# A change to a kernel

A Trainium2 kernel in raw Bass. Each change is traced through the code before it is run; then its result is given, and at the end why.

## The inputs

From the reference program:

~~~python
D_MODEL = 1024
BATCH = 1
SEQ = 1024
DEPTH = 2
DEC_BATCH = 8
DEC_SEQ = 8
PAST_LEN = 2048
PAGE_SIZE = 128
CONV_DIM = D_MODEL // 4
CONV_GROUPS = 4
CONV_W = 3
HG_WIDTH = D_MODEL // 4
HG_HEADS = 4
HG_DK = HG_WIDTH // HG_HEADS
HG_DV = HG_WIDTH // HG_HEADS
HG_CHUNK = 64
ATT_WIDTH = D_MODEL // 2
HEAD_DIM = 64
N_HEADS = ATT_WIDTH // HEAD_DIM
N_KV = 4
KV_WIDTH = N_KV * HEAD_DIM
IDX_HEADS = 8
IDX_DIM = 32
TOPK_MAX = 256
Q_BLOCK = 128
MIX_WIDTH = CONV_DIM + HG_WIDTH + ATT_WIDTH
N_MEM = 256
X_HEADS = 4
X_HEAD_DIM = 128
X_WIDTH = X_HEADS * X_HEAD_DIM
D_FF = 4 * D_MODEL
ROPE_THETA = 10000.0
LN_EPS = 1e-5
DN_ALPHA = (2 * DEPTH) ** 0.25
DN_BETA = (8 * DEPTH) ** -0.25
SPLIT_SIZES = (CONV_DIM, CONV_DIM, CONV_DIM, HG_WIDTH, HG_WIDTH, HG_WIDTH, HG_WIDTH,
               ATT_WIDTH, KV_WIDTH, KV_WIDTH, IDX_HEADS * IDX_DIM, IDX_DIM, IDX_HEADS)
SPLIT_POINTS = tuple(int(s) for s in np.cumsum(SPLIT_SIZES)[:-1])
N_IN = sum(SPLIT_SIZES)
F32 = jnp.float32
~~~

The reference program's inputs, by name, type and shape:

~~~text
x_prompt: float32 [1, 1024, 1024]
x_sample: float32 [8, 8, 1024]
cache_k: float32 [2, 160, 128, 4, 64]
cache_v: float32 [2, 160, 128, 4, 64]
cache_kidx: float32 [2, 160, 128, 32]
state_hgrn: float32 [2, 8, 4, 64, 64]
state_conv: float32 [2, 8, 2, 256]
cache_mem_k: float32 [2, 8, 256, 4, 128]
cache_mem_v: float32 [2, 8, 256, 4, 128]
page_table: int32 [8, 16]
mem_prompt: float32 [1, 256, 1024]
w_in: float32 [2, 1024, 3112]
w_conv: float32 [2, 3, 256]
hg_lb_logits: float32 [2, 256]
hg_norm: float32 [2, 256]
w_out: float32 [2, 1024, 1024]
ln1_g: float32 [2, 1024]
ln1_b: float32 [2, 1024]
w_xq: float32 [2, 1024, 512]
w_xk: float32 [2, 1024, 512]
w_xv: float32 [2, 1024, 512]
w_xo: float32 [2, 512, 1024]
ln2_g: float32 [2, 1024]
ln2_b: float32 [2, 1024]
w_up: float32 [2, 1024, 4096]
w_down: float32 [2, 4096, 1024]
ln3_g: float32 [2, 1024]
ln3_b: float32 [2, 1024]
~~~

## The kernel

This version passes the check below. Parts that the changes do not touch are left out, as marked.

~~~python
from contextlib import ExitStack
import concourse.bass as bass
from concourse import mybir
F32 = mybir.dt.float32
F32R = mybir.dt.float32r
BF16 = mybir.dt.bfloat16
U8 = mybir.dt.uint8
I32 = mybir.dt.int32
ALU = mybir.AluOpType
ACT = mybir.ActivationFunctionType
AX = mybir.AxisListType.X
P = 128
D = 1024
DEPTH = 2
SEQ = 1024
DB, DT = 8, 8
NS = DB * DT
TOK = SEQ + NS
NT = SEQ // P + 1
KC = D // P
PAST, PAGE = 2048, 128
NPG = PAST // PAGE
NPHYS = DB * NPG * 5 // 4
TOPK = 256
HD, NKV, NH = 64, 4, 8
IH, ID = 8, 32
NMEM, XH, XD = 256, 4, 128
DFF = 4 * D
NIN = 3112
LS = PAST + NS
EPS = 1e-5
ALPHA = (2 * DEPTH) ** 0.25
NEG = -1e30
GONE = -3e38
PICKED = -2e38
# ... lines 36 to 56 left out
class Chain:
    def __init__(self, eng, sem):
        self.eng, self.sem, self.n = eng, sem, 0
    def mark(self, ins):
        self.n += 1
        ins.then_inc(self.sem, 1)
    def wait(self):
        self.eng.wait_ge(self.sem, self.n)
# ... lines 65 to 69 left out
def build(nc, i, o):
    ctx = ExitStack()
    with ctx:
# ... lines 73 to 77 left out
        par = ctx.enter_context(nc.sbuf_tensor("par", [P, NPAR], F32))
        small = ctx.enter_context(nc.sbuf_tensor("small", [P, 192], F32))
        pages = ctx.enter_context(nc.sbuf_tensor("pages", [1, DB * NPG], I32))
        ps = ctx.enter_context(nc.psum_tensor("ps", [P, 8 * 512], F32))
        sems, stacks, rest = [], [ctx], {}
        def sem(name):
            s = (stacks[-1]).enter_context(nc.semaphore(name))
            sems.append(s)
            return s
        def at(region, off, *dims):
            n = 1
            for x in dims:
                n *= x
            base = (OFF[region] if isinstance(region, str) else region) + off
            if base < NHEAD:
                v = ar[:, base:base + n]
            else:
                v = rest["f32"][:, base - NHEAD:base - NHEAD + n]
            if len(dims) == 2:
                v = v.rearrange("p (a b) -> p a b", a=dims[0])
            if len(dims) == 3:
                v = v.rearrange("p (a b c) -> p a b c", a=dims[0], b=dims[1])
            if len(dims) == 4:
                v = v.rearrange("p (a b c d) -> p a b c d", a=dims[0], b=dims[1], c=dims[2])
            return v
        def cs(name):
            return cst[:, CST[name][0]:CST[name][1]]
        def bank(n, w=512):
            return ps[:, n * 512:n * 512 + w]
        def tcol(t):
            return slice(t * P, t * P + rows(t))
        ident = cs("ident")
# ... lines 110 to 117 left out
        stat = small[:, 96:192]
        chd, cha, chp = sem("chain_dve"), sem("chain_act"), sem("chain_pool")
        s_c, s_cn, s_x0, s_lb = sem("const_in"), sem("const_narrow_in"), sem("x_in_y"), sem("lb_steps")
        with nc.Block() as block:
# ... lines 122 to 137 left out
                dve.tensor_copy(cst16[:, :], at("X", 0, NCST16))
                dve.tensor_copy(msk[:, :], at("X", NCST16, NMASK))
# ... lines 140 to 152 left out
            def _(act):
                act.wait_ge(s_lb, 17)
                act.wait_ge(chd, 2)
                act.activation(stat[:, 6:10], stat[:, 6:10], ACT.Exp).then_inc(s_lb, 1)
        def clear_all():
            with nc.Block() as block:
                @block.gpsimd
                def _(pool):
                    lo = min(s.num for s in sems)
                    hi = max(s.num for s in sems)
                    pool.sem_clear(range(lo, hi + 1))
        env = dict(nc=nc, i=i, o=o, at=at, cs=cs, bank=bank, tcol=tcol, ps=ps, sem=sem, ident=ident, ident16=ident16,
# ... lines 165 to 167 left out
        with nc.Fori(0, DEPTH) as layer:
            env["layer"] = layer
            with nc.sbuf_tensor("arena_rest", [P, NARENA - NHEAD], F32) as rest["f32"]:
# ... lines 171 to 179 left out
                half = ctx.enter_context(ExitStack())
# ... lines 181 to 183 left out
            with (nc.sbuf_tensor("ffn_raw", [P, FFN_RAW], F32) as rest["f32"],
                  nc.sbuf_tensor("ffn_parts", [P, FFN_PARTS], F32R) as env["parts"]):
                ffn_block(env)
            clear_all()
def chains(e, eng, which):
    c = Chain(eng, {"dve": e["chd"], "act": e["cha"], "pool": e["chp"]}[which])
    c.n = e["counts"][which]
# ... lines 191 to 202 stand in the diff
    jobs, off = [], 0
    for t in range(2, NT - 1):
        jobs.append((off, t, 0, (t + 1) * P))
        off += (t + 1) * P
    jobs += [(off, NT - 1, 0, 1024), (off + 1024, NT - 1, 1024, 1024), (off + 2048, NT - 1, 2048, NS)]
    return jobs, off
def index_block(e):
    nc, i, o, at, bank, tcol, sem, layer = (e[k] for k in ("nc", "i", "o", "at", "bank", "tcol", "sem", "layer"))
    ident, w_idx = e["ident"], e["w_idx"]
    X = at("X", 0, NT, D)
    XT = at("A", 0, KC, TOK)
    wb = at("W", 0, KC, 296)
    kitc = at("W", 4096, 2, PAST)
# ... lines 216 to 224 left out
    S = at("S", 0, 4224 + LS)
    jobs, _ = score_jobs()
    steps = [(j, h) for j in range(len(jobs)) for h in range(IH)]
    s_x = [sem(f"x_tiles{n}") for n in range(3)]
    s_w, s_kit, s_par, s_kid = (sem(n) for n in ("w_index", "cached_kidx", "params", "kidx_out"))
    s_tp, s_ta, s_td = sem("xt_done"), sem("xt_copied_act"), sem("xt_copied_dve")
    s_zp, s_zi, s_ro, s_qp, s_qk = (sem(n) for n in ("zidx_done", "zidx_copied", "roped", "qk_turned", "qk_copied"))
    s_qb, s_qz = sem("sample_q_spread"), sem("sample_q_zeroed")
    s_sp, s_sr, s_sd = sem("score_done"), sem("score_relu"), sem("score_added")
    with nc.Block() as block:
        @block.sync
        def _(sp):
# ... lines 237 to 240 left out
            sp.dma_start(X[0:NS, NT - 1, :], o["y_sample"].rearrange("b t d -> (b t) d")).then_inc(s_x[2], 16)
            sp.dma_start(wb, lay(i["w_in"], layer).rearrange("l (k p) n -> p (l k) n", p=P)[:, :, A_QI:NIN]
# ... lines 243 to 251 stand in the diff
            sp.dma_start(lay(o["kidx_sample"], layer).rearrange("l b t d -> (l b t) d"),
                         kio[0:NS, NT - 1, :]).then_inc(s_kid, 16)
            sp.wait_ge(s_kid, 32)
            sp.wait_ge(s_par, 16)
            sp.wait_ge(s_kit, 16 * DB * NPG)
        @block.tensor
        def _(pe):
# ... lines 259 to 293 left out
            for n, (j, h) in enumerate(steps):
                _, t, k0, w = jobs[j]
# ... lines 296 to 317 left out
        def _(act):
# ... lines 319 to 337 left out
            for n, (j, h) in enumerate(steps):
                _, t, k0, w = jobs[j]
# ... lines 340 to 349 left out
        def _(dve):
# ... lines 351 to 388 left out
            for n, (j, h) in enumerate(steps):
                off, t, k0, w = jobs[j]
# ... lines 391 to 413 left out
def mixer_block(e):
    nc, i, o, at, bank, tcol, sem, layer = (e[k] for k in ("nc", "i", "o", "at", "bank", "tcol", "sem", "layer"))
    ident, par, ps = e["ident"], e["par"], e["ps"]
# ... lines 417 to 419 left out
    kT = at("X", 4 * TOK, 2, TOK)
    V = at("X", 6 * TOK, NT, 256)
    S = at("S", 0, 4224 + LS)
    M16 = at("M", 0, 2304 + LS // 2).bitcast(BF16)
    CH, CB, CC, GQ = (at("C", n * 2 * TOK, 2, TOK) for n in range(4))
    GF, GG = CH, CC
    nU = 2 * (SEQ + 2)
    UP = at("U", 0, 2, SEQ + 2)
# ... lines 428 to 431 left out
    cst0 = par[:, 8:8 + 4 * DB].rearrange("p (c b j) -> p c b j", c=2, b=DB)
    s_wl = [sem(f"w_mix{n}") for n in range(2)]
# ... lines 434 to 443 stand in the diff
        "hg_zeroed", "hg_att", "hg_att_kept", "hg_k_turned", "hg_k_copied", "hg_update", "hg_state", "hg_o", "hg_o_copied"))
    s_vb, s_n1, s_n2, s_n3, s_n4 = (sem(n) for n in ("hg_v_spread", "hg_sq", "hg_sum", "hg_rs", "hg_norm"))
    BB = at("W", 0, 2, TOK)
    QT = at("W", 2 * TOK, 2, TOK)
    KH = at("W", 4 * TOK, 2, TOK)
# ... lines 449 to 456 stand in the diff
    KHT = at("M", 1792, 2, 256)
    lvl = lambda n: e["msk"][:, n * P:(n + 1) * P]
# ... lines 459 to 461 left out
    def products_until(g, n):
        c = 0
        for gg, (ta, tb) in enumerate(HG_GROUPS):
            for nn in range(8):
                for t in range(ta, tb):
                    c += not (t == NT - 1 and nn and LEVELS[nn - 1] >= DT)
                if (gg, nn) == (g, n):
                    return c
    with nc.Block() as block:
        @block.sync
        def _(sp):
            for n, (c0, w) in enumerate(WBLK):
                if n >= 2:
                    if n == 2:
                        sp.wait_ge(s_fp, 4)
                    if n == 3:
                        sp.wait_ge(s_fp, 8)
                    if n == 4:
                        sp.wait_ge(s_up, NT)
                    if n == 5:
                        sp.wait_ge(s_up, 2 * NT)
# ... lines 483 to 485 left out
                if n == 3:
# ... lines 487 to 491 left out
                    sp.dma_start(lay(o["v_prompt"], layer).rearrange("l b (t p) d -> p (l b t) d", p=P),
                                 V[:, 0:NT - 1, :]).then_inc(s_co, 16)
# ... lines 494 to 515 left out
        def _(pe):
# ... lines 517 to 567 left out
            def heads_att(t, lhs, rhs, c0):
                nonlocal na
                R = rows(t)
                if na >= 2:
                    pe.wait_ge(s_ad, na - 1)
                cols = slice(t * P - c0, t * P - c0 + R)
                for h in range(4):
                    c, hh = h // 2, h % 2
                    part = slice(64 * hh, 64 * hh + 64)
                    ins = pe.matmul(bank(2 * (na % 2) + hh)[0:R, c * P:c * P + R], lhs[part, c, cols],
                                    rhs[part, c, cols], start=True, stop=True)
                ins.then_inc(s_ap, 1)
                na += 1
# ... lines 581 to 631 left out
            for g, (ta, tb) in enumerate(HG_GROUPS):
                for n in range(8):
# ... lines 634 to 636 left out
                    else:
                        pe.wait_ge(s_kk, 1)
                        if g == 0:
                            pe.wait_ge(s_hz, 1)
                    for t in range(ta, tb):
# ... lines 642 to 648 stand in the diff
                if g == 0:
                    pe.wait_ge(s_qs, 1)
# ... lines 651 to 661 left out
        def _(act):
# ... lines 663 to 665 left out
            def feat():
                f = nf[0]
                nf[0] += 1
                act.wait_ge(s_fp, f + 1)
                if f == 8:
                    act.wait_ge(s_cu, 1)
                act.copy(dst[f // 2][:, f % 2, :], ps[:, (f % 2) * 1536:(f % 2) * 1536 + TOK]).then_inc(s_fe, 1)
            def turned(n, t, chunks):
                act.wait_ge(s_rp, n + 1)
                src = bank(n % 2, chunks * P).rearrange("p (c s) -> p c s", c=chunks)[:, :, 0:rows(t)]
                if chunks == 2:
                    act.copy(kT[:, :, tcol(t)], src).then_inc(s_re, 1)
                else:
                    act.mul(qT[:, :, tcol(t)], src, HD ** -0.5).then_inc(s_re, 1)
            for _ in range(8):
                feat()
            for n in range(2):
                for t in range(NT):
                    u, R = NT * n + t, rows(t)
                    act.wait_ge(s_up, u + 1)
                    if u >= 2:
                        act.wait_ge(s_rot, u - 1)
                    if n == 0:
                        act.copy(V[0:R, t, :], bank(6 + u % 2)[0:R, 256:512])
                        act.copy(zk[0:R, u % 2, 0:256], bank(6 + u % 2)[0:R, 0:256]).then_inc(s_ue, 1)
                    else:
                        act.copy(zk[0:R, u % 2, :], bank(6 + u % 2)[0:R, :]).then_inc(s_ue, 1)
                    if t >= 2:
                        turned(NT * n + t - 2, t - 2, 2 + 2 * n)
                for t in (NT - 2, NT - 1):
# ... lines 696 to 724 stand in the diff
                    if t >= 2:
                        act.wait_ge(s_pp, t - 1)
                    act.copy(KHT[0:R, t % 2, :], bank(4, 256)[0:R, :]).then_inc(s_ke, 1)
                    act.wait_ge(s_op, t + 1)
                    for hh in range(2):
                        part = slice(64 * hh, 64 * hh + 64)
                        ins = act.copy(YT[part, 2:4, tcol(t)],
                                       bank(5 + hh, 256)[part].rearrange("p (c s) -> p c s", c=2)[:, :, 0:R])
                    ins.then_inc(s_oe, 1)
            act.wait_ge(s_oe, NT)
            act.activation(QT, YT[:, 2:4, :], ACT.Square).then_inc(s_n1, 1)
            act.wait_ge(s_n2, 1)
            for n in range(2):
                ins = act.activation(E0[:, n, :], ps[:, n * 1536:n * 1536 + TOK], ACT.Identity,
                                     bias=e["eps_t"], scale=1.0 / HD)
                ch.mark(ins)
            ch.wait()
            ch(act.activation(KH, E0, ACT.Ln))
            act.activation(KH, KH, ACT.Exp, scale=-0.5).then_inc(s_n3, 1)
            keep(e, ch, "act")
        @block.gpsimd
        def _(pool):
# ... lines 747 to 750 left out
            pool.wait_ge(s_fe, 6)
# ... lines 752 to 756 left out
            pool.engine_nop().then_inc(s_cu, 1)
            def rotate(n, t, w):
# ... lines 759 to 779 left out
                else:
# ... lines 781 to 793 left out
                    pool.engine_nop().then_inc(s_rot, 1)
# ... lines 795 to 798 left out
            for c in range(2):
                for part in range(3):
                    a = 512 * part
                    if part < 2:
                        dst, src, n = CB[:, c, a:a + 512], lambda j: UP[:, c, a + j:a + j + 512], 512
                    else:
                        dst, src, n = (CB[:, c, SEQ:TOK].rearrange("p (b s) -> p b s", b=DB),
# ... lines 806 to 810 left out
                    ch(pool.tensor_scalar(a1, src(1), w0[:, 1, c:c + 1], None, ALU.mult))
                    ch(pool.tensor_tensor(a0, a0, a1, ALU.add))
                    ch(pool.tensor_scalar(a1, src(2), w0[:, 2, c:c + 1], None, ALU.mult))
# ... lines 814 to 827 stand in the diff
                ch.mark(pool.tensor_scalar(GF[:, c, :], GF[:, c, :], e["oml"][:, c:c + 1], e["lb"][:, c:c + 1],
                                           ALU.mult, ALU.add))
# ... lines 830 to 846 stand in the diff
                    m = LEVELS[n - 1]
                    ww = w if m < DT or g < 2 else 2 * P
# ... lines 849 to 855 stand in the diff
                        ch.mark(pool.tensor_tensor(out[c][:, :, 0, :], ref, b[c][:, :, 0, :], ALU.subtract))
                        ch.mark(pool.tensor_tensor(out[c][:, :, 1, :], b[c][:, :, 1, :], ref, ALU.subtract))
# ... lines 858 to 864 stand in the diff
                    ch.wait()
# ... lines 866 to 875 stand in the diff
                        mult(n)
            for h in range(4):
                if h == 0:
                    pool.wait_ge(s_hin, 16)
                else:
                    pool.wait_ge(s_pp, NT - 1 + h)
# ... lines 882 to 888 stand in the diff
            pool.wait_ge(s_n1, 1)
            pool.tensor_tensor(YT[:, 2:4, :], YT[:, 2:4, :], GG, ALU.mult).then_inc(s_n4, 1)
            keep(e, ch, "pool")
# ... lines 892 to 914 stand in the diff
            for x in sel[:5]:
# ... lines 916 to 929 stand in the diff
                for n in range(8):
                    m = LEVELS[n - 1] if n else 0
                    for t in range(ta, tb):
# ... lines 933 to 935 left out
                        dve.wait_ge(s_ap, na + 1)
                        if g and n == 0:
                            dve.wait_ge(s_op, t - 2)
                        src = ps[:, 1024 * (na % 2):1024 * (na % 2) + 1024].rearrange("p (b s) -> p b s", b=2)
                        out = att[:, slot(t), :].rearrange("p (b s) -> p b s", b=2)
                        for b in range(2):
                            ins = dve.copy_predicated(
                                out[0:R, b, :].rearrange("p (c s) -> p c s", c=2)[:, :, 0:R],
                                lvl(n)[0:R, 0:R].unsqueeze(1).broadcast_to([R, 2, R]),
# ... lines 945 to 954 stand in the diff
                        if t == 0:
                            dve.wait_ge(s_E, 1)
# ... lines 957 to 980 left out
            ch.wait()
            for c in range(2):
                ch(dve.tensor_tensor(QT[:, c, :], KH[:, c, :], E0[:, c, :], ALU.mult))
                ch(dve.scalar_tensor_tensor(QT[:, c, :], QT[:, c, :], -0.5, KH[:, c, :], ALU.mult, ALU.mult))
# ... lines 985 to 993 stand in the diff
    ident, ident16, ps = e["ident"], e["ident16"], e["ps"]
# ... lines 995 to 1008 stand in the diff
    s_zs, s_zm, s_ze, s_zn, s_zt, s_zp, s_zo = (sem(n) for n in (
        "ss_done", "ss_max", "ss_exp", "ss_scaled", "ss_turned", "ss_pv", "ss_out"))
    s_zt_copied = sem("ss_turned_copied")
    groups, by_step = [], {}
    for n in range(nsteps + 1):
        mine = []
        if n < nsteps:
            for j0 in range(0, n // NH + 1, 4):
                mine.append(("p", n, j0, min(4, n // NH + 1 - j0)))
        if n % NH == 0 and n:
            mine.append(("y", n // NH - 1, 0, 4))
# ... lines 1020 to 1029 stand in the diff
        eng.wait_ge(s_tg, q + 1)
        kind, n, j0, cnt = g
        if kind == "p":
            if n >= 2:
                eng.wait_ge(s_pv, n - 1)
            ins = copy(PT[:, n % 2, j0 * P:(j0 + cnt) * P], bank(4 + q % 2, cnt * P))
        else:
            ins = copy(YT[:, 4:8, tcol(n)], bank(4 + q % 2).rearrange("p (c s) -> p c s", c=4))
        ins.then_inc((s_ga, s_gd)[q % 2], 1)
    with nc.Block() as block:
# ... lines 1040 to 1052 stand in the diff
                t, h = divmod(n, NH)
                W = (t + 1) * P
                kv, g = divmod(h, 2)
# ... lines 1056 to 1067 left out
            for n in range(nsteps + 1):
                if n + 1 < nsteps:
                    scores(n + 1)
                for q, (kind, x, j0, cnt) in by_step[n]:
# ... lines 1072 to 1078 left out
                    else:
                        pe.wait_ge(s_on, x + 1)
# ... lines 1081 to 1084 left out
                if n < nsteps:
                    t, h = divmod(n, NH)
                    if h == 0 and t >= 2:
                        pe.wait_ge(s_on, t - 1)
                    for q, (kind, x, j0, cnt) in by_step[n]:
# ... lines 1090 to 1092 left out
                        for j in range(j0, j0 + cnt):
                            ins = pe.matmul(bank(6 + t % 2)[:, h * HD:(h + 1) * HD], PT[:, n % 2, j * P:(j + 1) * P],
                                            V[:, j, (h // 2) * HD:(h // 2 + 1) * HD],
# ... lines 1096 to 1107 stand in the diff
                    b = min(a + 512, LS)
                    pe.matmul(ps[:, a:b], e["spread"][0:NS, bp, :], M16[0:NS, 4608 + a:4608 + b],
                              start=True, stop=False, skip_group_check=True)
# ... lines 1111 to 1118 stand in the diff
                for g in range(5):
                    cnt = min(4, NPG + 1 - 4 * g)
                    if 5 * bp + g >= 2:
                        pe.wait_ge(s_zt_copied, 5 * bp + g - 1)
                    for k in range(cnt):
                        j = 4 * g + k
                        w = P if j < NPG else NS
                        ins = pe.transpose(bank(5 + (5 * bp + g) % 2)[0:w, k * P:(k + 1) * P],
                                           PS[:, j * P:j * P + w], ident)
# ... lines 1128 to 1145 stand in the diff
                W = (n // NH + 1) * P
                act.wait_ge(s_mx, n + 1)
                if n >= 2:
                    act.wait_ge(s_tg, max(q for q, g in by_step[n - 2] if g[0] == "p") + 1)
                if n % NH == 0 and n >= 2 * NH:
                    act.wait_ge(s_on, n // NH - 1)
# ... lines 1152 to 1162 left out
            for bp in range(DB // 2):
                act.wait_ge(s_zm, bp + 1)
                if bp:
                    act.wait_ge(s_zt, 5 * bp)
                act.activation(PS, ps[:, 0:LS], ACT.Exp, bias=NM[:, 0:1], accum_out=RS[:, 0:1]).then_inc(s_ze, 1)
                for g in range(5):
# ... lines 1169 to 1187 stand in the diff
                for pair in range(2):
                    for g in range(2):
# ... lines 1190 to 1192 left out
            ch.wait()
            dve.engine_nop().then_inc(s_qa, 1)
            def rowmax(n):
                W = (n // NH + 1) * P
# ... lines 1197 to 1202 left out
            for n in range(nsteps + 1):
                if n + 1 < nsteps:
                    rowmax(n + 1)
                if n and n % NH == 0:
# ... lines 1207 to 1214 left out
                    dve.tensor_tensor(yo[:, t % 2, :].rearrange("p (h d) -> p h d", h=NH),
                                      bank(6 + t % 2).rearrange("p (h d) -> p h d", h=NH),
                                      ri.unsqueeze(2).broadcast_to([P, NH, HD]), ALU.mult).then_inc(s_on, 1)
# ... lines 1218 to 1239 stand in the diff
class Norm:
    def __init__(self, e, name, X, lnt):
        self.e, self.X, self.g, self.b = e, X, lnt[:, 0:D], lnt[:, D:2 * D]
        sem = e["sem"]
# ... lines 1244 to 1248 left out
    def load(self, sp, n, layer):
        sp.dma_start(self.g, lay(self.e["i"]["ln"], layer)[:, n, :].broadcast_to([P, D])).then_inc(self.in_, 16)
        sp.dma_start(self.b, lay(self.e["i"]["ln"], layer)[:, n + 1, :].broadcast_to([P, D])).then_inc(self.in_, 16)
    def stats(self, ch, dve, t):
        R, k = rows(t), t % 2
# ... lines 1254 to 1256 left out
        ch.wait()
# ... lines 1258 to 1261 left out
        R, k = rows(t), t % 2
# ... lines 1263 to 1267 left out
        R, k = rows(t), t % 2
# ... lines 1269 to 1277 left out
        R = rows(t)
# ... lines 1279 to 1284 left out
def out_block(e):
    nc, i, o, at, bank, tcol, sem, layer = (e[k] for k in ("nc", "i", "o", "at", "bank", "tcol", "sem", "layer"))
    ident, ps = e["ident"], e["ps"]
    X, YT = at("X", 0, NT, D), at("A", 0, KC, TOK)
# ... lines 1289 to 1403 left out
def cross_block(e):
    nc, i, o, at, bank, tcol, sem, layer = (e[k] for k in ("nc", "i", "o", "at", "bank", "tcol", "sem", "layer"))
    ident, ps = e["ident"], e["ps"]
    X, HT = at("X", 0, NT, D), at("A", 0, KC, TOK)
# ... lines 1408 to 1410 left out
    r0 = 2048 + XH * TOK
# ... lines 1412 to 1618 left out
def ffn_block(e):
    nc, i, o, at, bank, tcol, sem, layer = (e[k] for k in ("nc", "i", "o", "at", "bank", "tcol", "sem", "layer"))
    ps = e["ps"]
    X, HT = at("X", 0, NT, D), at("A", 0, KC, TOK)
# ... lines 1623 to 1814 left out
    for n, half in ((64, 32), (32, 16)):
# ... lines 1816 to 1833 left out
    for bp in range(4):
# ... lines 1835 to 1848 left out
def kernel(**inputs):
# ... lines 1850 to 1856 left out
    par = np.concatenate([chunks(x["w_conv"]).reshape(DEPTH, P, 6), chunks(x["hg_norm"]).reshape(DEPTH, P, 2),
                          np.transpose(x["state_conv"].reshape(DEPTH, DB, 2, 2, P), (0, 4, 3, 1, 2)).reshape(DEPTH, P, 32)],
                         axis=2)
    arrays = {
        "x_prompt": x["x_prompt"], "x_sample": x["x_sample"],
# ... lines 1862 to 1869 stand in the diff
        "memT": x["mem_prompt"][0].T,
        "page_table": x["page_table"].reshape(1, DB * NPG),
# ... lines 1872 to 1878 left out
    ins = {k: nc.dram_tensor("in_" + k, v.shape, mybir.dt.from_np(v.dtype), kind="ExternalInput").ap()
           for k, v in arrays.items()}
# ... lines 1881 to 1886 left out
    kv = lambda a, b, s: a.reshape(DEPTH, b, s, NKV, HD)
# ... lines 1888 to 1891 left out
~~~

## The check

Each version is built for the chip and then run in the instruction-level simulator with its race detector on. The run must end, and the outputs must be finite and agree with the reference within bounds. A version can fail by a data race, a semaphore race, a deadlock, NaN or inf, wrong values, a read of memory that it has not written, or a refusal by the build. The simulator fills memory that was never written with NaN and refuses most reads of bytes that still belong to an earlier tile.

## Change 1, to the kernel above

~~~diff
--- before.py
+++ after.py
@@ -191,12 +191,31 @@
     return c
 def keep(e, c, which):
     e["counts"][which] = c.n
-def for_pages(eng, e, b, load):
-    with eng.Fori(0, NPG // 4) as q:
-        phys = [eng.value_load(e["pages"][0:1, bass.ds(b * NPG + q * 4 + k, 1)], min_val=0, max_val=NPHYS - 1)
-                for k in range(4)]
-        for k in range(4):
-            load(q * 4 + k, bass.ds(e["layer"] * NPHYS + phys[k], 1))
+def selections():
+    jobs, soff = score_jobs()
+    return [(off, w, P, t * (t + 1) // 2 * P) for off, t, _, w in jobs[:6]], (soff, LS, NS, 4608)
+def topk(e, dve, ch):
+    S, M16, top = e["at"]("S", 0, 4224 + LS), e["at"]("M", 0, 2304 + LS // 2).bitcast(BF16), e["stat"][:, 80:88]
+    s_k1, s_k2 = e["s_topk"]
+    def rounds(x, count):
+        off, w, R, _ = x
+        s = S[0:R, off:off + w]
+        for k in range(count):
+            dve.max(top[0:R], s).then_inc(s_k1, 1)
+            dve.wait_ge(s_k1, k + 1)
+            dve.match_replace(s, top[0:R], s, GONE).then_inc(s_k2, 1)
+            dve.wait_ge(s_k2, k + 1)
+        dve.sem_clear(s_k1)
+        dve.sem_clear(s_k2)
+    def mark_picked(x):
+        off, w, R, moff = x
+        ch(dve.tensor_scalar(M16[0:R, moff:moff + w], S[0:R, off:off + w], PICKED, NEG, ALU.is_gt, ALU.mult))
+    return rounds, mark_picked
+def for_pages(eng, e, first, load):
+    phys = [eng.value_load(e["pages"][0:1, first + k:first + k + 1], min_val=0, max_val=NPHYS - 1)
+            for k in range(NPG // 2)]
+    for k in range(NPG // 2):
+        load(k, bass.ds(e["layer"] * NPHYS + phys[k], 1))
 def lay(x, layer):
     return x[bass.ds(layer, 1)]
 def score_jobs():
@@ -243,9 +262,11 @@
                          ).then_inc(s_w, 16)
             sp.dma_start(e["par"][:, :], lay(i["params"], layer).rearrange("l p n -> (l p) n")).then_inc(s_par, 16)
             for b in range(DB):
-                for_pages(sp, e, b, lambda pg, page: sp.dma_start(
-                    kitc[32 * (b % 4):32 * (b % 4) + 32, b // 4, bass.ds(pg * PAGE, PAGE)],
-                    i["kidxT"][page].rearrange("n d s -> (n d) s")).then_inc(s_kit, 16))
+                for half in range(2):
+                    k0 = half * (PAST // 2)
+                    for_pages(sp, e, b * NPG + half * (NPG // 2), lambda pg, page: sp.dma_start(
+                        kitc[32 * (b % 4):32 * (b % 4) + 32, b // 4, k0 + pg * PAGE:k0 + (pg + 1) * PAGE],
+                        i["kidxT"][page].rearrange("n d s -> (n d) s")).then_inc(s_kit, 16))
             sp.wait_ge(s_ro, NT)
             sp.dma_start(lay(o["kidx_prompt"], layer).rearrange("l b (t p) d -> p (l b t) d", p=P),
                          kio[:, 0:NT - 1, :]).then_inc(s_kid, 16)
@@ -434,10 +455,10 @@
     s_fp, s_fe, s_up, s_ue, s_rp, s_re, s_rot = (sem(n) for n in (
         "feat_done", "feat_copied", "tok_done", "tok_copied", "rot_turned", "rot_copied", "rotated"))
     s_krd = [sem(f"k_rows_out{n}") for n in range(2)]
-    s_qs = sem("hg_qk_scaled")
+    s_qs, s_kd, s_tk = sem("hg_qk_scaled"), sem("hg_end_diff"), sem("topk_tiles_done")
     s_cu, s_cv, s_co = (sem(n) for n in ("conv_u", "conv_done", "mix_out"))
     s_hin, s_oa = sem("hg_state_in"), sem("hg_sample_att_o")
-    s_k1, s_k2 = sem("topk_max"), sem("topk_gone")
+    e["s_topk"] = sem("topk_max"), sem("topk_gone")
     s_sg, s_lf, s_kk, s_b, s_D, s_E, s_G = (sem(n) for n in (
         "hg_sigmoid", "hg_logf", "hg_gate", "hg_cumsum", "hg_diff", "hg_exp", "hg_level"))
     s_hz, s_ap, s_ad, s_kp, s_ke, s_pp, s_sv, s_op, s_oe = (sem(n) for n in (
@@ -449,8 +470,8 @@
     S0 = at("W", 6 * TOK, DB, 2, HD)
     VB = at("W", 6 * TOK + 1024, DB, HD)
     E0 = at("A", 4 * TOK, 2, TOK)
-    GL = [at("A", 6 * TOK + 768 * n, 2, 384) for n in range(2)]
-    KK = CB
+    GL = [at("A", 6 * TOK, 2, 384), at("S", 2 * TOK, 2, 384), at("A", 6 * TOK + 768, 2, 384)]
+    KK = at("S", 0, 2, TOK)
     YT = at("A", 0, KC, TOK)
     att = at("U", 0, 4, 512)
     slot = lambda t: t % 3 if t < NT - 1 else 3
@@ -642,7 +663,7 @@
                         if t == NT - 1 and m >= DT:
                             continue
                         if n:
-                            heads_att(t, GL[n % 2], GL[n % 2], ta * P)
+                            heads_att(t, GL[(7 * g + n) % 3], GL[(7 * g + n) % 3], ta * P)
                         else:
                             heads_att(t, KK, GQ, 0)
                 pe.wait_ge(s_ad, na)
@@ -696,29 +717,30 @@
                     turned(NT * n + t, t, 2 + 2 * n)
             feat()
             feat()
+            act.wait_ge(s_fe, 10)
+            act.activation(GF, GF, ACT.Sigmoid).then_inc(s_sg, 1)
             for t in range(NT):
                 u, R = 2 * NT + t, rows(t)
                 act.wait_ge(s_up, u + 1)
                 act.copy(GI[0:R, t, :], bank(6 + u % 2, 256)[0:R, :]).then_inc(s_ue, 1)
+            act.wait_ge(s_kk, 1)
+            act.activation(GF, GF, ACT.Ln).then_inc(s_lf, 1)
             feat()
             feat()
-            act.wait_ge(s_fe, 12)
-            act.activation(GG, GG, ACT.Sigmoid)
-            act.activation(GF, GF, ACT.Sigmoid).then_inc(s_sg, 1)
-            act.wait_ge(s_cv, 2)
-            act.wait_ge(s_kk, 1)
-            act.activation(GF, GF, ACT.Ln).then_inc(s_lf, 1)
             act.wait_ge(s_b, 1)
             act.activation(E0, BB, ACT.Exp).then_inc(s_E, 1)
-            act.wait_ge(s_D, 1)
+            act.wait_ge(s_kd, 1)
             act.activation(KH, KH, ACT.Exp).then_inc(s_E, 1)
-            nt = 0
             for g, (ta, tb) in enumerate(HG_GROUPS):
                 w = min(tb * P, TOK) - ta * P
                 for n in range(1, 8):
                     ww = w if LEVELS[n - 1] < DT or g < 2 else 2 * P
-                    act.wait_ge(s_D, 1 + 7 * g + n)
-                    act.activation(GL[n % 2][:, :, 0:ww], GL[n % 2][:, :, 0:ww], ACT.Exp).then_inc(s_E, 1)
+                    x = GL[(7 * g + n) % 3][:, :, 0:ww]
+                    act.wait_ge(s_D, 7 * g + n)
+                    act.activation(x, x, ACT.Exp).then_inc(s_E, 1)
+                if g == 2:
+                    act.wait_ge(s_fe, 12)
+                    act.activation(GG, GG, ACT.Sigmoid).then_inc(s_sg, 1)
                 for t in range(ta, tb):
                     R = rows(t)
                     act.wait_ge(s_kp, t + 1)
@@ -814,14 +836,11 @@
                     ch(pool.tensor_tensor(a0, a0, a1, ALU.add))
                     ch(pool.tensor_tensor(dst, dst, a0, ALU.mult))
             pool.engine_nop().then_inc(s_cv, 1)
-            pool.wait_ge(s_fp, 12)
-            pool.wait_ge(s_up, 3 * NT)
-            ch(pool.tensor_copy(YT[:, 0:2, :], CB))
-            pool.engine_nop().then_inc(s_cv, 1)
             pool.wait_ge(s_co, 64)
             ch(pool.memset(st(0), 0.0))
             pool.memset(at("U", 0, 2048), 0.0).then_inc(s_hz, 1)
             pool.wait_ge(s_sg, 1)
+            pool.wait_ge(s_tk, 1)
             ch(pool.tensor_scalar(KK, GF, -1.0, 1.0, ALU.mult, ALU.add))
             for c in range(2):
                 ch.mark(pool.tensor_scalar(KK[:, c, :], KK[:, c, :], e["oml"][:, c:c + 1], None, ALU.mult))
@@ -830,17 +849,6 @@
             ch.wait()
             pool.engine_nop().then_inc(s_kk, 1)
             pool.wait_ge(s_b, 1)
-            for c in range(2):
-                for v, n, m in ((slice(0, SEQ), NT - 1, P), (slice(SEQ, TOK), DB, DT)):
-                    bv = BB[:, c, v].rearrange("p (n m) -> p n m", m=m)
-                    ch.mark(pool.tensor_tensor(KH[:, c, v].rearrange("p (n m) -> p n m", m=m),
-                                               bv[:, :, m - 1:m].broadcast_to([P, n, m]), bv, ALU.subtract))
-            ch.wait()
-            pool.engine_nop().then_inc(s_D, 1)
-            pool.wait_ge(s_E, 2)
-            ch.mark(pool.tensor_tensor(QT, GQ, E0, ALU.mult))
-            ch(pool.tensor_tensor(KH, KK, KH, ALU.mult))
-            pool.engine_nop().then_inc(s_qs, 1)
             for g, (ta, tb) in enumerate(HG_GROUPS):
                 w = min(tb * P, TOK) - ta * P
                 def views(n, x, c0):
@@ -849,7 +857,13 @@
                     return [x[:, c, c0:c0 + ww].rearrange("p (n a m) -> p n a m", a=2, m=m) for c in range(2)]
                 def diff(n):
                     m = LEVELS[n - 1]
-                    out, b = views(n, GL[n % 2], 0), views(n, BB, ta * P)
+                    L = 7 * g + n
+                    if L == 2:
+                        pool.wait_ge(s_fp, 12)
+                        pool.wait_ge(s_up, 3 * NT)
+                    if L > 3:
+                        pool.wait_ge(s_ap, products_until((L - 4) // 7, (L - 4) % 7 + 1))
+                    out, b = views(n, GL[L % 3], 0), views(n, BB, ta * P)
                     for c in range(2):
                         nb = b[c].shape[1]
                         ref = b[c][:, :, 0, m - 1:m].broadcast_to([P, nb, m])
@@ -858,7 +872,7 @@
                     ch.wait()
                     pool.engine_nop().then_inc(s_D, 1)
                 def mult(n):
-                    out, k, q = views(n, GL[n % 2], 0), views(n, KK, ta * P), views(n, GQ, ta * P)
+                    out, k, q = views(n, GL[(7 * g + n) % 3], 0), views(n, KK, ta * P), views(n, GQ, ta * P)
                     for c in range(2):
                         ch.mark(pool.tensor_tensor(out[c][:, :, 0, :], out[c][:, :, 0, :], k[c][:, :, 0, :], ALU.mult))
                         ch.mark(pool.tensor_tensor(out[c][:, :, 1, :], out[c][:, :, 1, :], q[c][:, :, 1, :], ALU.mult))
@@ -866,10 +880,6 @@
                     pool.engine_nop().then_inc(s_G, 1)
                 for n in range(8):
                     if n < 7:
-                        if n >= 2:
-                            pool.wait_ge(s_ap, products_until(g, n - 1))
-                        elif g:
-                            pool.wait_ge(s_ap, products_until(g - 1, 7 - n))
                         diff(n + 1)
                     if n:
                         pool.wait_ge(s_E, 2 + 7 * g + n)
@@ -882,7 +892,7 @@
                 pool.tensor_tensor(VB[0:NS], GI[0:NS, NT - 1, h * HD:(h + 1) * HD].unsqueeze(1).broadcast_to([NS, DB, HD]),
                                    e["cs"]("batch")[0:NS].unsqueeze(2).broadcast_to([NS, DB, HD]), ALU.mult
                                    ).then_inc(s_vb, 1)
-            pool.wait_ge(s_oe, NT)
+            pool.wait_ge(s_sg, 2)
             for c in range(2):
                 ch.mark(pool.tensor_scalar(GG[:, c, :], GG[:, c, :], hgn[:, c:c + 1], None, ALU.mult))
             ch.wait()
@@ -892,23 +902,8 @@
         @block.vector
         def _(dve):
             ch = chains(e, dve, "dve")
-            jobs, soff = score_jobs()
-            sel = [(off, w, P, t * (t + 1) // 2 * P) for off, t, _, w in jobs[:6]] + [(soff, LS, NS, 4608)]
-            top = e["stat"][:, 0:8]
-            def rounds(x, count):
-                off, w, R, _ = x
-                s = S[0:R, off:off + w]
-                for k in range(count):
-                    dve.max(top[0:R], s).then_inc(s_k1, 1)
-                    dve.wait_ge(s_k1, k + 1)
-                    dve.match_replace(s, top[0:R], s, GONE).then_inc(s_k2, 1)
-                    dve.wait_ge(s_k2, k + 1)
-                dve.sem_clear(s_k1)
-                dve.sem_clear(s_k2)
-            def mark_picked(x):
-                off, w, R, moff = x
-                ch.mark(dve.tensor_scalar(M16[0:R, moff:moff + w], S[0:R, off:off + w], PICKED, NEG,
-                                          ALU.is_gt, ALU.mult))
+            sel, _ = selections()
+            rounds, mark_picked = topk(e, dve, ch)
             ch.mark(dve.tensor_copy(M16[:, 0:P], e["causal"]))
             ch.mark(dve.memset(M16[:, P:2 * P], 0.0))
             ch.mark(dve.tensor_copy(M16[:, 2 * P:3 * P], e["causal"]))
@@ -916,14 +911,23 @@
                 with dve.Fori(0, TOPK // 8 // 4) as _:
                     rounds(x, 4)
                 mark_picked(x)
-            with dve.Fori(0, TOPK // 8 // 8) as _:
-                rounds(sel[6], 4)
+            dve.engine_nop().then_inc(s_tk, 1)
             dve.wait_ge(s_lf, 1)
-            dve.wait_ge(s_fp, 12)
             dve.wait_ge(s_up, 3 * NT)
             for c in range(2):
                 ins = dve.tensor_tensor_scan(BB[:, c, :], e["start16"], GF[:, c, :], 0.0, ALU.mult, ALU.add)
             ins.then_inc(s_b, 1)
+            dve.wait_ge(s_b, 1)
+            dve.wait_ge(s_fp, 12)
+            for c in range(2):
+                for v, n, m in ((slice(0, SEQ), NT - 1, P), (slice(SEQ, TOK), DB, DT)):
+                    bv = BB[:, c, v].rearrange("p (n m) -> p n m", m=m)
+                    ch.mark(dve.tensor_tensor(KH[:, c, v].rearrange("p (n m) -> p n m", m=m),
+                                              bv[:, :, m - 1:m].broadcast_to([P, n, m]), bv, ALU.subtract))
+            ch.wait()
+            dve.engine_nop().then_inc(s_kd, 1)
+            dve.wait_ge(s_cv, 1)
+            ch.mark(dve.tensor_copy(YT[:, 0:2, :], CB))
             na = 0
             dve.wait_ge(s_hz, 1)
             for g, (ta, tb) in enumerate(HG_GROUPS):
@@ -945,10 +949,12 @@
                                 src[0:R, b, 0:256].rearrange("p (c s) -> p c s", c=2)[:, :, 0:R])
                         ins.then_inc(s_ad, 1)
                         na += 1
-                    if g == 0:
-                        rounds(sel[6], TOPK // 8 // 16)
-                    else:
-                        rounds(sel[5], TOPK // 8 // 16)
+                    rounds(sel[5], 1 + (g == 2))
+                    if g == 0 and n == 2:
+                        dve.wait_ge(s_E, 2)
+                        ch.mark(dve.tensor_tensor(QT, GQ, E0, ALU.mult))
+                        ch(dve.tensor_tensor(KH, KK, KH, ALU.mult))
+                        dve.engine_nop().then_inc(s_qs, 1)
                 for t in range(ta, tb):
                     if t < NT - 1:
                         dve.wait_ge(s_pp, t + 1)
@@ -985,9 +991,7 @@
                 ch(dve.scalar_tensor_tensor(QT[:, c, :], QT[:, c, :], 1.5, KH[:, c, :], ALU.add, ALU.mult))
             dve.wait_ge(s_n4, 1)
             ch(dve.tensor_tensor(YT[:, 2:4, :], YT[:, 2:4, :], QT, ALU.mult))
-            for x in sel[5:]:
-                mark_picked(x)
-            ch.wait()
+            mark_picked(sel[5])
             keep(e, ch, "dve")
 def attend_block(e):
     nc, i, o, at, bank, tcol, sem, layer = (e[k] for k in ("nc", "i", "o", "at", "bank", "tcol", "sem", "layer"))
@@ -995,14 +999,15 @@
     qT, kT, V = at("X", 0, 4, TOK), at("X", 4 * TOK, 2, TOK), at("X", 6 * TOK, NT, 256)
     YT = at("A", 0, KC, TOK)
     M16 = at("M", 0, 2304 + LS // 2).bitcast(BF16)
-    KC_ = [at("W", 4096 * n, 2, PAST) for n in range(2)]
-    VC = [at("C", 4096 * n, NPG, 256) for n in range(2)]
+    KV = [[at(*x, NPG // 2, 512) for x in half] for half in (
+        (("W", 0), ("W", 4096)), (("C", 0), ("C", 4096)), (("X", 0), ("S", 0)))]
     Pb, PT = at("S", 0, 2, SEQ), at("S", 2 * SEQ, 2, SEQ)
     PS, PTS = at("S", 4 * SEQ, LS), at("G", 0, NPG + 1, P)
-    yo, QA = at("U", 0, 2, 512), at("U", 1024, DB, 2, 32)
+    yo, QA, YR = at("U", 0, 2, 512), at("U", 1024, DB, 2, 32), at("U", 1536, 256)
     RS, NM, RI = e["stat"][:, 0:16], e["stat"][:, 16:18], e["stat"][:, 24:40]
     nsteps = (NT - 1) * NH
-    s_kc, s_vc = [sem(f"k_cached{n}") for n in range(2)], [sem(f"v_cached{n}") for n in range(2)]
+    s_kv = [sem(f"kv_cached{n}") for n in range(3)]
+    s_zk, s_zv, s_zw = sem("ss_mask"), sem("ss_o_copied"), sem("ss_o_turned")
     s_ss, s_mx, s_ex, s_tg, s_ga, s_gd, s_pv, s_on = (sem(n) for n in (
         "s_done", "s_max", "s_exp", "p_turned", "p_copied_act", "p_copied_dve", "pv_done", "o_scaled"))
     s_qz, s_qa = sem("qa_zeroed"), sem("qa_ready")
@@ -1020,10 +1025,6 @@
         by_step[n] = [(len(groups) + k, g) for k, g in enumerate(mine)]
         groups += mine
     ngp = len(groups)
-    def values_in(eng, b):
-        for_pages(eng, e, b, lambda pg, page: eng.dma_start(
-            VC[b % 2][:, bass.ds(pg, 1), :].rearrange("p a n -> p (a n)"),
-            i["cache_v"][page].rearrange("n s d -> (n s) d")).then_inc(s_vc[b % 2], 16))
     def waits_group(eng, q):
         eng.wait_ge((s_ga, s_gd)[q % 2], q // 2 + 1)
     def copy_group(eng, copy, q, g):
@@ -1040,13 +1041,15 @@
         @block.sync
         def _(sp):
             for b in range(DB):
-                if b >= 2:
-                    sp.wait_ge(s_zs, b // 2)
-                for_pages(sp, e, b, lambda pg, page: sp.dma_start(
-                    KC_[b % 2][:, :, bass.ds(pg * PAGE, PAGE)],
-                    i["kT"][page].rearrange("n (c p) s -> p (n c) s", c=2)).then_inc(s_kc[b % 2], 16))
-                if b < 2:
-                    values_in(sp, b)
+                if b == 2:
+                    sp.wait_ge(s_on, NT - 1)
+                    sp.wait_ge(s_qa, 1)
+                if b >= 3:
+                    sp.wait_ge(s_zp, b - 2)
+                for half in range(2):
+                    for_pages(sp, e, b * NPG + half * (NPG // 2), lambda pg, page: sp.dma_start(
+                        KV[b % 3][half][:, pg, :],
+                        i["kv"][page].rearrange("n p w -> (n p) w")).then_inc(s_kv[b % 3], 16))
         @block.tensor
         def _(pe):
             def scores(n):
@@ -1096,12 +1099,13 @@
                                             start=(j == 0), stop=(j == t))
                     ins.then_inc(s_pv, 1)
             pe.wait_ge(s_qa, 1)
+            pe.wait_ge(s_zk, 1)
             pe.wait_ge(s_ga, (ngp + 1) // 2)
             pe.wait_ge(s_gd, ngp // 2)
             pe.wait_ge(s_on, NT - 1)
             for bp in range(DB // 2):
-                for n in range(2):
-                    pe.wait_ge(s_kc[n], 16 * NPG * (bp + 1))
+                for b in (2 * bp, 2 * bp + 1):
+                    pe.wait_ge(s_kv[b % 3], 16 * NPG * (b // 3 + 1))
                 if bp:
                     pe.wait_ge(s_ze, bp)
                 for a in range(0, LS, 512):
@@ -1111,8 +1115,12 @@
                     for b2 in range(2):
                         for pair in range(2):
                             r0 = 32 * (2 * b2 + pair)
-                            keys = KC_[b2][:, pair, a:b] if a < PAST else kT[:, pair, SEQ:TOK]
-                            ins = pe.matmul(ps[r0:r0 + 32, a:b], QA[:, 2 * bp + b2, pair, :], keys,
+                            keys, out = kT[:, pair, SEQ:TOK], ps[r0:r0 + 32, a:b]
+                            if a < PAST:
+                                j = a // PAGE
+                                keys = KV[(2 * bp + b2) % 3][j // 8][:, j % 8:j % 8 + 4, pair * P:(pair + 1) * P]
+                                out = out.rearrange("p (j s) -> p j s", s=PAGE)
+                            ins = pe.matmul(out, QA[:, 2 * bp + b2, pair, :], keys,
                                             start=False, stop=True, skip_group_check=True)
                 ins.then_inc(s_zs, 1)
                 pe.wait_ge(s_zn, bp + 1)
@@ -1128,18 +1136,20 @@
                     ins.then_inc(s_zt, 1)
                 pe.wait_ge(s_zt_copied, 5 * bp + 5)
                 if bp:
+                    pe.wait_ge(s_zv, bp)
+                for b2 in range(2):
+                    out, cols = bank(7, 256)[64 * b2:64 * b2 + 64, :], slice(64 * b2, 64 * b2 + 64)
+                    for j in range(NPG):
+                        pe.matmul(out, PTS[:, j, cols], KV[(2 * bp + b2) % 3][j // 8][:, j % 8, 256:512],
+                                  start=(j == 0), stop=False)
+                    pe.matmul(out, PTS[0:NS, NPG, cols], V[0:NS, NT - 1, :], start=False, stop=True).then_inc(s_zp, 1)
+                pe.wait_ge(s_zv, bp + 1)
+                if bp:
                     pe.wait_ge(s_zo, bp)
-                for b2 in range(2):
-                    pe.wait_ge(s_vc[b2], 16 * NPG * (bp + 1))
-                    for pair in range(2):
-                        c0 = 32 * (2 * b2 + pair)
-                        for j in range(NPG + 1):
-                            if j < NPG:
-                                lhs, rhs = VC[b2][:, j, pair * P:(pair + 1) * P], PTS[:, j, c0:c0 + 32]
-                            else:
-                                lhs, rhs = V[0:NS, NT - 1, pair * P:(pair + 1) * P], PTS[0:NS, j, c0:c0 + 32]
-                            ins = pe.matmul(bank(7)[:, c0:c0 + 32], lhs, rhs, start=(j == 0), stop=(j == NPG))
-                ins.then_inc(s_zp, 1)
+                for pair in range(2):
+                    ins = pe.transpose(bank(7)[:, 256 + pair * P:256 + (pair + 1) * P], YR[:, pair * P:(pair + 1) * P],
+                                       ident)
+                ins.then_inc(s_zw, 1)
         @block.scalar
         def _(act):
             def exp(n):
@@ -1169,19 +1179,21 @@
                     cnt, w = (4, P) if g < 4 else (1, NS)
                     act.wait_ge(s_zt, 5 * bp + g + 1)
                     if bp and g == 0:
-                        act.wait_ge(s_zp, bp)
+                        act.wait_ge(s_zp, 2 * bp)
                     act.copy(PTS[0:w, 4 * g:4 * g + cnt, :].rearrange("p a b -> p (a b)"),
                              bank(5 + (5 * bp + g) % 2, cnt * P)[0:w]).then_inc(s_zt_copied, 1)
-                if bp < DB // 2 - 1:
-                    act.wait_ge(s_zp, bp + 1)
-                    values_in(act, 2 * bp + 2)
-                    values_in(act, 2 * bp + 3)
+                act.wait_ge(s_zp, 2 * bp + 2)
+                if bp:
+                    act.wait_ge(s_zw, bp)
+                act.copy(YR, bank(7, 256)).then_inc(s_zv, 1)
         @block.gpsimd
         def _(pool):
             pool.memset(at("U", 1024, DB * 64), 0.0).then_inc(s_qz, 1)
         @block.vector
         def _(dve):
             ch = chains(e, dve, "dve")
+            _, samples = selections()
+            rounds, mark_picked = topk(e, dve, ch)
             dve.wait_ge(s_qz, 1)
             for k in range(2):
                 part = slice(64 * k, 64 * k + 64)
@@ -1218,22 +1230,28 @@
                 for q, g in by_step[n]:
                     if q % 2:
                         copy_group(dve, dve.tensor_copy, q, g)
+                if 2 * NH <= n < nsteps and n % 3:
+                    rounds(samples, 1)
+            mark_picked(samples)
+            dve.engine_nop().then_inc(s_zk, 1)
             for bp in range(DB // 2):
                 dve.wait_ge(s_zs, bp + 1)
                 dve.tensor_reduce(NM[:, 0:1], ps[:, 0:LS], AX, ALU.max, negate=True).then_inc(s_zm, 1)
                 dve.wait_ge(s_ze, bp + 1)
                 ch(dve.reciprocal(RI[:, 0:1], RS[:, 0:1]))
                 dve.tensor_scalar(PS, PS, RI[:, 0:1], None, ALU.mult).then_inc(s_zn, 1)
-                dve.wait_ge(s_zp, bp + 1)
+                dve.wait_ge(s_zw, bp + 1)
                 for k in range(2):
                     for g in range(2):
                         for b2 in range(2):
-                            src = bank(7, P)[64 * k:64 * k + 64, 64 * b2:64 * b2 + 64].rearrange(
-                                "p (a x s) -> p a x s", a=2, s=DT)[:, :, 2 * k + g, :]
-                            s0 = SEQ + (2 * bp + b2) * DT
-                            ins = dve.tensor_copy(YT[64 * g:64 * g + 64, 4 + k:8:2, s0:s0 + DT], src)
-                            if (k, g, b2) != (1, 1, 1):
-                                ch.mark(ins)
+                            src = bank(7)[64 * k:64 * k + 64, 256:512].rearrange(
+                                "p (a b q x s) -> p a b q x s", a=2, b=2, q=2, s=DT)
+                            for pair in range(2):
+                                s0 = SEQ + (2 * bp + b2) * DT
+                                ins = dve.tensor_copy(YT[64 * g:64 * g + 64, 4 + 2 * pair + k, s0:s0 + DT],
+                                                      src[:, pair, b2, pair, 2 * k + g, :])
+                                if (k, g, b2, pair) != (1, 1, 1, 1):
+                                    ch.mark(ins)
                 ins.then_inc(s_zo, 1)
             dve.wait_ge(s_zo, DB // 2)
             keep(e, ch, "dve")
@@ -1862,8 +1880,9 @@
         "w_in": x["w_in"], "w_out": x["w_out"], "w_xq": x["w_xq"], "w_xk": x["w_xk"], "w_xv": x["w_xv"],
         "w_xo": x["w_xo"], "w_up": x["w_up"], "w_down": x["w_down"],
         "kidxT": np.swapaxes(x["cache_kidx"].reshape(DEPTH * NPHYS, PAGE, ID), 1, 2),
-        "kT": np.swapaxes(x["cache_k"].reshape(DEPTH * NPHYS, PAGE, NKV * HD), 1, 2),
-        "cache_v": x["cache_v"].reshape(DEPTH * NPHYS, PAGE, NKV * HD),
+        "kv": np.concatenate([
+            np.moveaxis(x["cache_k"].reshape(DEPTH * NPHYS, PAGE, 2, P), 1, 3).swapaxes(1, 2).reshape(DEPTH * NPHYS, P, 256),
+            x["cache_v"].reshape(DEPTH * NPHYS, PAGE, NKV * HD)], axis=2),
         "state_hgrn": x["state_hgrn"],
         "mem_kT": np.transpose(x["cache_mem_k"], (0, 1, 3, 4, 2)),
         "mem_v": x["cache_mem_v"].reshape(DEPTH, DB, NMEM, XH * XD),
~~~

### Trace

1. Hunks in order.
 - `selections`, `topk` and a straight-line `for_pages` are added. `top` moves to stat[:, 80:88].
 - index_block: page loads come in halves of 8 pages, on `s_kit`.
 - mixer: adds `s_kd` and `s_tk`; `GL` becomes three slots (A, S, A); `KK` moves from `CB` to S.
 - PE: level slots are taken modulo 3.
 - act: Sigmoid and Ln of `GF` move ahead of the last two `feat()` calls; `GG`'s Sigmoid moves to g == 2.
 - pool: loses the `YT` copy, the `KH` difference, the `QT`/`KH` products and two waits.
 - DVE: takes that work over and leaves the sample top-k to attend.
 - attend: K and V share three rotating buffers `KV`; PV now goes to bank 7[0:256], is copied to `YR`, then transposed to bank 7[256:512].
 - host: array `kv` replaces `kT` and `cache_v`.

2. Page loads. Per b, two calls cover pages b*16 + 0..7 and 8..15. For b=0 the columns are 0..1023 and 1024..2047. Total `s_kit` = 16*8*16, as waited. The lambda runs at once, so `k0`, `half` and `b` are current. Eight loaded values are live instead of four; how the builder recycles registers is not printed.

3. Top-k counts. `rounds(sel[5], 1 + (g == 2))` runs 8 + 8 + 16 = 32 times with three groups. For samples, `2 * NH <= n < nsteps and n % 3` covers n = 16..63, 48 values less 16 multiples of 3, giving 32. Both equal TOPK//8. Each round waits on `s_k1` and `s_k2` before the clear on the same engine.

4. Does the new `KK` in S destroy scores? Jobs sit at 0, 384, 896, 1536, 2304 and 3200, with samples at 4224. `KK` is 0..2175 and `GL[1]` is 2176..2943, both under sel[:5], which ends at 3200. `pool.wait_ge(s_tk, 1)` precedes the `KK` write, and `s_tk` follows `mark_picked` through a waiting `ch`. That closes it.

5. `GL` reuse. Level L uses slot L%3. L=1 is in S; L=2 is in A, over XT, and waits for `s_fp` 12 and `s_up` 3*NT. L=4 waits for products through (0,1), the previous reader of slot 1. L=8 waits for (0,5), and L=21 for (2,4). Act waits `s_D` 7g+n and pool waits `s_E` 2+7g+n; with `E0` and `KH` as the first two exponentials the counts agree.

6. DVE's new work. `BB` at W 0..2175 is written after `s_up` 3*NT but before `s_fp` 12. Which weights lie there for the last features is in left-out lines; `KH` at W 4352 does wait for `s_fp` 12, consistent with the last block occupying the upper half. `QT` and `KH` products wait `s_E` 2, and PE waits `s_qs`. The `YT[:, 0:2]` copy waits `s_cv` 1, with all projections finished.

7. Can act and pool block each other? Act waits `s_kk` before Ln. Pool needs `s_co` 64, `s_sg` 1 and `s_tk` 1. `s_sg` 1 comes before act's wait, and the GI copies too. DVE's first five selections wait on nothing printed from act. PE can finish features 10 and 11 without act copying them, since they use banks 0-2 and 3-5. No printed cycle.

8. PSUM after the reorder. Features 10 and 11 are copied after Ln, hence after `s_kk`. PE at g=0, n=0 waits `s_kk` and `s_hz`, then writes banks 0 and 1. Formerly `s_kk` implied both feature copies through `s_fe` 12 and `s_sg`; now it does not. Whether PE also waits on `s_fe` 12 before its product loop lies in lines 517 to 567, left out. The Trainium skill's PSUM page makes a same-bank, same-quadrant overlap an error, so this is the place that could fail. The printed lines do not settle it either way.

9. Pool's `st(0)` memset also loses its `s_fp` 12 guard. `st` is defined in left-out lines; `s_co` 64 still guards it. The U memset overlaps `UP` and `att`; conv is finished by pool's own chain.

10. `GG`. Sigmoid at g == 2 waits `s_fe` 12; pool's `hgn` multiply waits `s_sg` 2. The `YT` multiply still waits `s_n1`, which follows `s_oe` NT. Fine.

11. `KV` regions. Each part is 8*512 = 4096. Slot 2 uses X 0..4095 (inside `qT`, ending at 4352) and S 0..4095 (`Pb` and `PT`). The b == 2 load waits `s_on` 8 and `s_qa`. The last `s_on` follows every PV, so the scores and transposes feeding it are done, and `QA`'s reads of `qT` are closed by `s_qa`. `PS` starts at S 4096, over the sample scores, but its first write follows `s_zs`, behind `s_zk`, hence after `mark_picked(samples)`.

12. `KV` rotation. b=3 waits `s_zp` 1, b=4 waits 2, b=7 waits 5: each is the PV of b-3. PE waits 256 for b=0,1; 256 and 512 for b=2,3; 768 for b=6,7. A slot's second load is issued only after its first was consumed, so increments do not mix. bp=1 needs b=3, which needs only b=0's PV: no cycle.

13. Layout. Host K is [page, p, c*128+s] and V is [page, s, 256]. For a=1536, j=12: half 1, pages 4..7, columns pair*128.., giving [128,4,128] against an output viewed as 4x128. V takes columns 256:512. Right.

14. PV. b2 selects 64 columns of `PTS`, and the output is partitions 64*b2.. by 256. The two accumulation groups lie in different quadrants, which the PSUM page calls independent. `YR` at U 1536..1791 follows `QA`, which ends at 1536; all 128 rows are written.

15. Does PE's PV of bp=1 collide with DVE still reading bank 7[256:512] of bp=0? PE waits only `s_zv` there, not `s_zo`. However, it passed `s_zn` 2 earlier, and DVE issues that after the bp=0 copies. The skill's VectorE page says the next op starts only after the pipe empties, so those reads are over. Act's `YR` copy comes later still. The transposes wait `s_zv` bp+1 and `s_zo` bp.

16. Output copy. Column order after the transpose is (b, q, x, s); `src[:, pair, b2, pair, 2 * k + g, :]` picks V pair = row pair, and goes to chunk 4+2*pair+k. For pair=1, k=0, g=1: head 5, chunk 6, rows 64..127. Correct. `PTS` reuse waits `s_zp` 2*bp, both PVs of the previous pair.

17. Weighing. No fault is shown by the printed lines. The largest doubt is step 8, an Activation read of banks 0-2 against the first product matmuls, whose guard would be unseen; the `st(0)` location is a smaller one. The riskiest printed access, the b == 2 load over `qT` and `Pb`, is closed by `sp.wait_ge(s_on, NT - 1)` and `sp.wait_ge(s_qa, 1)`. The forecast is a pass, with a data race as the main alternative.

Verdict before the run: it passes the check (chance of passing: 60 in 100).

### Result

The version passed the check.

## Why change 1 passed

A near version failed with a data race:

~~~text
RaceCondition: Single-core race (core 0)
READ(arena_rest) without proper synchronization with prior op WRITE(arena_rest) which is Activation instruction #228, but this READ is only synchronized with Activation instructions through #227.
Prior Instruction I-4946 : ACT Activation wait:S[feat_copied]>=12 out=[dt.float32@arena_rest_set+22240:[[31108, 128], [1, 2176]]] in=[dt.float32@arena_rest_set+22240:[[31108, 128], [1, 2176]], 0, 1, 0] func=ActivationFunctionType.Sigmoid 
[cut]
~~~

From that version to this one:

~~~diff
--- before.py
+++ after.py
@@ -739,4 +739,7 @@
                     act.wait_ge(s_D, 7 * g + n)
                     act.activation(x, x, ACT.Exp).then_inc(s_E, 1)
+                if g == 2:
+                    act.wait_ge(s_fe, 12)
+                    act.activation(GG, GG, ACT.Sigmoid).then_inc(s_sg, 1)
                 for t in range(ta, tb):
                     R = rows(t)
@@ -751,6 +754,4 @@
                                        bank(5 + hh, 256)[part].rearrange("p (c s) -> p c s", c=2)[:, :, 0:R])
                     ins.then_inc(s_oe, 1)
-            act.wait_ge(s_fe, 12)
-            act.activation(GG, GG, ACT.Sigmoid)
             act.wait_ge(s_oe, NT)
             act.activation(QT, YT[:, 2:4, :], ACT.Square).then_inc(s_n1, 1)
@@ -892,5 +893,5 @@
                                    e["cs"]("batch")[0:NS].unsqueeze(2).broadcast_to([NS, DB, HD]), ALU.mult
                                    ).then_inc(s_vb, 1)
-            pool.wait_ge(s_oe, NT)
+            pool.wait_ge(s_sg, 2)
             for c in range(2):
                 ch.mark(pool.tensor_scalar(GG[:, c, :], GG[:, c, :], hgn[:, c:c + 1], None, ALU.mult))
~~~

The easiest place to break is the moved gate activation. `act.activation(GG, GG, ACT.Sigmoid)` used to stand before the Sigmoid on `GF`, so Pool's old `pool.wait_ge(s_oe, NT)` covered it: Activation raised `s_oe` NT only much later.

The near version put it after the loop that raises `s_oe`, with no increment, and kept that wait. `s_oe` NT then proves only the last copy before the Sigmoid. The message fits: I-4946, the Sigmoid waiting `feat_copied` >= 12, is Activation instruction #228, while the READ is synchronised only through #227. The reader is not named; likely it is Pool's `tensor_scalar` on `GG` with `hgn`.

The passing version gives the Sigmoid its own signal, `.then_inc(s_sg, 1)`, at `g == 2`, and Pool waits `s_sg` 2. The first increment is the `GF` Sigmoid on the same engine, so 2 means both. Dropping `s_oe` NT is safe for `YT`: its multiply waits `s_n1`, raised by the Square that itself follows `act.wait_ge(s_oe, NT)`.

The rule comes from code and message: a wait covers only work up to the increment it counts.

The trace in hindsight. The forecast was right. Step 10 closed the place where the near version failed, though briefly; step 17 ranked another access as riskiest.

Step 15 is false in "the next op starts only after the pipe empties": the VectorE page adds that an op that is not held starts earlier. The order holds by `s_zn` 2, whose increment is on DVE's `tensor_scalar`, a compute instruction behind the bp=0 copies; by that page's held model, too, the last copy reads PSUM from partition 64, the next `tensor_reduce` from partition 0, so it is held until the copies finish.

The counts in steps 3, 4, 5, 11 and 12 recount correctly. Step 8 rested on left-out lines; the pass settles that doubt for the simulator, as it does step 9's `st(0)` and step 2's registers. The chip was not run.

To carry over. When a producer moves past the increment that a consumer on another engine waits for, check that the consumer's wait counts an increment on the producer itself, on a later compute instruction or drain of its engine, or on something behind a wait for it. When a wait is replaced, check that later accesses it also guarded keep a path, as `YT` does here through `s_n1`.
